# A change to a kernel

A Trainium2 kernel in raw Bass. Each change is traced through the code before it is run; then its result is given, and at the end why.

## The inputs

From the reference program:

~~~python
D_MODEL = 1024
BATCH = 1
SEQ = 256
DEPTH = 2
N_A_LAYERS = DEPTH // 2
N_B_LAYERS = DEPTH - N_A_LAYERS
EPS = 1e-6
PLE_DIM = 256
D_FF = ((8 * D_MODEL // 3 + 255) // 256) * 256
A_KEY_DIM = 128
A_HEADS = D_MODEL // A_KEY_DIM
A_VAL_DIM = D_MODEL // A_HEADS
A_WIDTH = A_HEADS * A_KEY_DIM
A_CHUNK = 64
B_HEADS = 16
B_NOPE = 128
B_ROPE = 64
B_VDIM = 128
B_Q_LORA = 512
B_KV_LORA = 256
Q_BLOCK = 128
ROPE_THETA = 10000.0
HEAD_DIM = 64
MOBA_HEADS = D_MODEL // (2 * HEAD_DIM)
NSA_HEADS = D_MODEL // (2 * HEAD_DIM)
NSA_KV_GROUPS = 2
NSA_HPG = NSA_HEADS // NSA_KV_GROUPS
MOBA_BLOCK = 256
MOBA_TOPK = 3
CMP_LEN = 32
CMP_STRIDE = 16
SLC_BLOCK = 64
SLC_TOPN = 16
WINDOW = 512
Q_CHUNK = 128
RMS_EPS = 1e-6
NEG = -1e9
FORCE_BONUS = 1e4
MOBA_W = MOBA_HEADS * HEAD_DIM
NSA_W = NSA_HEADS * HEAD_DIM
KV_W = NSA_KV_GROUPS * HEAD_DIM
SPLITS = [MOBA_W] * 4 + [NSA_W] + [KV_W] * 6 + [3 * NSA_HEADS] + [NSA_W]
D_IN = sum(SPLITS)
_drawn_inputs = setup_inputs
def setup_inputs(seed=0):
    out = dict(first_inputs(seed))
    for name, value in second_inputs(seed + 1).items():
        if name != "x":
            out[name + "_2"] = value
    return out
def setup_inputs(seed=0):
    import zlib
    import numpy as np
    out = dict(_drawn_inputs(seed))
    spreads = {}
    factors = {'a_out_gain': 4.461,
     'kv_norm_in': 8.0,
     'kv_latent_norm': 8.0,
     'b_q_norm': 8.0,
     'b_ada_2': 2.849,
     'pe_k_2': 8.0}
    for name, (base, spread) in spreads.items():
        noise = np.random.default_rng([zlib.crc32(name.encode()), seed]).standard_normal(out[name].shape)
        drawn = base * np.exp(spread * noise) if base else spread * noise
        out[name] = __import__('jax').numpy.asarray(drawn.astype(out[name].dtype))
    for name, factor in factors.items():
        out[name] = (out[name] * factor).astype(out[name].dtype)
    return out
~~~

## The kernel

This version passes the check below. Parts that the changes do not touch are left out, as marked.

~~~python
import numpy as np
import concourse.bass as bass
from concourse import mybir
F32 = mybir.dt.float32
F32R = mybir.dt.float32r
BF16 = mybir.dt.bfloat16
I32 = mybir.dt.int32
U32 = mybir.dt.uint32
ACT = mybir.ActivationFunctionType
ALU = mybir.AluOpType
AX = mybir.AxisListType
P = 128
T = 256
TB = T // P
D = 1024
KD = D // P
# ... lines 17 to 22 left out
HC = CH // 2
NRAW = 2
NSLOT = 4
AHEAD = NSLOT - 1
# ... lines 27 to 32 left out
NOPE, ROPE, VDIM = 128, 64, 128
SCALE_B = float((NOPE + ROPE) ** -0.5)
HEADS_C = 8
DH = 64
GROUPS = 2
# ... lines 38 to 44 stand in the diff
C_CMPD, C_CMPM, C_ROWV, C_FREQ, C_SIGN, C_SWAP, C_LVL = 1152, 1182, 1212, 1214, 1215, 1216, 1344
C_HALF = C_LVL + P // 2 * len(LEVELS)
C_N = C_HALF + 2
def shape_constants():
# ... lines 49 to 59 left out
    for b in range(TB):
        d = (b * P + p)[:, None] - (np.arange(CMP_T) * 16 + 31)[None, :]
        c[:, C_CMPD + b * CMP_T:C_CMPD + (b + 1) * CMP_T] = np.maximum(d, 0)
        c[:, C_CMPM + b * CMP_T:C_CMPM + (b + 1) * CMP_T] = np.where(d >= 0, 0.0, NEG)
# ... lines 64 to 76 left out
        self.at, self.count, self.last = at, {}, None
    def __call__(self, sem, name=None, by=1):
        n = self.count.get(sem.name, 0) + by
        self.count[sem.name] = n
        self.last = (sem, n)
# ... lines 82 to 86 left out
        self.last = (sem, self.count[sem.name])
def chunk_table():
    first, n = {}, 0
    sizes = []
    for f, after in ((0, [("hgrn", 16), ("aout", 4)]), (1, [("ple0", 5), ("kvd", 2)]),
                     (2, [("dq", 2), ("kvup", 4), ("uq", 8), ("bout", 8)]), (3, [("ple1", 5)])):
        sizes += [(f"in{f}", 2 * PAIRS), (f"out{f}", PAIRS)] + after
    for l in range(2):
        sizes += [(f"win{l}", 16), (f"wout{l}", 4)]
    for name, size in sizes:
        first[name] = n
        n += size
    return first, n
def build(nc, io, known):
    at = {}
    first, n_chunks = chunk_table()
    used = {first["kvd"] + 1: (HC, 0)}
    parts = {first["kvd"] + 1: (2, 0)}
# ... lines 105 to 112 stand in the diff
        landings.append([(landings[c - NRAW][h] if c >= NRAW else 0) + parts.get(c, (1, 1))[h] for h in range(2)])
    names = ["x_landed", "ident_landed", "const_landed", "gains_landed", "others_landed", "ple_landed", "cmp_landed", "out_landed", "landed00", "landed01", "landed10", "landed11",
             "hi_ready", "lo_ready", "pe_groups", "act_steps", "dve_steps", "pool_steps",
             "gate_scaled", "up_scaled", "silu_ready", "hidden_ready", "hidden_hi", "hidden_lo", "mod_landed0", "mod_landed1", "mod_steps"]
    sem = {n: nc.alloc_semaphore(n) for n in names}
    landed = [[sem[f"landed{r}{h}"] for h in range(2)] for r in range(NRAW)]
    hi_ready, lo_ready, pe_groups = sem["hi_ready"], sem["lo_ready"], sem["pe_groups"]
    act_steps, dve_steps, pool_steps = sem["act_steps"], sem["dve_steps"], sem["pool_steps"]
    gate_scaled, up_scaled, silu_ready = sem["gate_scaled"], sem["up_scaled"], sem["silu_ready"]
    hidden_ready, hidden_hi, hidden_lo = sem["hidden_ready"], sem["hidden_hi"], sem["hidden_lo"]
    def when(name):
        s, n = known[name] if known else ("pe_groups", 1)
        return sem[s], n
# ... lines 126 to 141 left out
    const = fixed("const", [P, C_N])
# ... lines 143 to 156 left out
    small = fixed("small", [P, 64])
# ... lines 158 to 258 left out
    ksd = place("ksd", [P, GROUPS, T])
    kwd = place("kwd", [P, GROUPS, T])
    y_at = posn[0]
    vmt = place("vmt", [P, TB, HEADS_C, DH])
    vst = place("vst", [P, TB, GROUPS, DH])
    vwt = place("vwt", [P, TB, GROUPS, DH])
    zm = place("zm", [P, 4, T])
    zn = place("zn", [P, 4, T])
    kcz = place("kcz", [P, GROUPS, 2, 16])
    vcz = place("vcz", [P, 2, DH])
    gates = place("gates", [P, TB, 24])
    cbias = place("cbias", [P, TB, HEADS_C, 16], BF16)
    ghr = place("ghr", [DH, P])
# ... lines 272 to 274 left out
    gh = place("gh", [DH, 64])
    gx = place("gx", [DH, 64])
    wc2 = place("wc2", [DH, 3, DH])
    temp_at = posn[0]
    kA = place("kA", [P, 4, T])
    win = place("win", [P, 2, 16, 2 * CMP_T])
    wc1 = place("wc1", [P, 2, 16, DH])
# ... lines 282 to 295 left out
    gates_f = place("gates_f", [24, T])
# ... lines 297 to 299 left out
    bank = [twin[i // 2][:, i % 2, :] for i in range(8)]
    ident = const[:, C_IDENT:C_IDENT + P]
# ... lines 302 to 319 left out
    def two(ap):
        return ap.rearrange("p (a n) -> p a n", a=2)
    def f32(ap):
        return ap.bitcast(F32)
    def half_columns(c, h):
        return slice(HC * h, HC * h + (used[c][h] or 8)) if c in used else slice(HC * h, HC * (h + 1))
    def slot(w, c, k):
        rows, cols = k
# ... lines 328 to 334 stand in the diff
    block_ctx = nc.Block()
    block = block_ctx.__enter__()
    @block.sync
    def _(sp):
# ... lines 339 to 341 left out
        def load(c, k, src):
            r, n = k
            if c in used:
                half_free(c, 1)
                dst = w_raw[:, c % NRAW, 0:r * n].rearrange("p (k n) -> p k n", k=r)
                sp.dma_start(dst, src.rearrange("(k p) n -> p k n", p=P)).then_inc(landed[c % NRAW][0], 16)
                return
            for h in range(2):
                load_half(c, h, r, src[r // 2 * P * h:r // 2 * P * (h + 1), :])
        def load_half(c, h, r, src, i2=0):
            half_free(c, h, i2)
            sp.dma_start(w_raw[:, c % NRAW, HC * h:HC * (h + 1)].rearrange("p (k n) -> p k n", k=r // 2),
                         src.rearrange("(k p) n -> p k n", p=P)).then_inc(landed[c % NRAW][h], 16)
# ... lines 355 to 404 left out
        for u in range(8):
            c = first["uq"] + u
            half_free(c, 1)
            for at_, width in ((0, NOPE), (NOPE, ROPE)):
                for h in range(2):
                    src = io["b_w_uq"][0][:, (2 * u + h) * (NOPE + ROPE) + at_:(2 * u + h) * (NOPE + ROPE) + at_ + width]
                    col = 2 * at_ + h * width
                    sp.dma_start(w_raw[:, c % NRAW, 0:4 * 384].rearrange("p (k n) -> p k n", k=4)[:, :, col:col + width],
                                 src.rearrange("(k p) n -> p k n", p=P)).then_inc(landed[c % NRAW][0], 16)
# ... lines 414 to 436 left out
    def _(pool):
        did = Steps(at)
# ... lines 439 to 464 left out
        def reduce_angles():
# ... lines 466 to 468 left out
            src = ang
            for part in (part1, part2, part3):
# ... lines 471 to 473 left out
                G.tensor_tensor(red[:, :], mag[:, :], src[:, :], ALU.add).then_inc(*did(pool_steps))
                src = red
# ... lines 476 to 525 left out
        G.tensor_scalar(sin[:, :], sin[:, :], const[:, C_SIGN:C_SIGN + 1], None, ALU.mult).then_inc(*did(pool_steps, "rope"))
# ... lines 527 to 542 left out
        for l in range(2):
            pool.wait_ge(*when(("x", 9 + l, 3)))
            for z in (kcz, ghr):
                last = nc.gpsimd.memset(z[tuple(slice(None) for _ in z.shape)], 0.0).then_inc(*did(pool_steps))
            nc.gpsimd.memset(small[:, 32:33], 0.0).then_inc(*did(pool_steps, ("zeros", l)))
            for kv, name in enumerate(("ck", "cv")):
                pool.dma_start(wc1[:, kv, :, :], io[f"w_{name}1_2"][l].rearrange("(r p) e -> p r e", p=P)).then_inc(sem["cmp_landed"], 16)
                for n in ((0, 1), (2,))[kv]:
                    pool.dma_start(wc2[:, n, :], io[f"w_{name}2_2"][l]).then_inc(sem["cmp_landed"], 16)
# ... lines 552 to 555 left out
    def _(act):
        did = Steps(at)
        A = nc.scalar.activation
        others = [(pos_i[0:1, :], io["positions"]), (vrow1[0:88, :], io["rows1"]), (vrow2[0:64, :], io["rows2"])]
        act.dma_start(const[:, 0:P], io["consts"][:, 0:P]).then_inc(sem["ident_landed"], 16)
        act.dma_start(vrow0[0:103, :], io["rows0"]).then_inc(sem["gains_landed"], 16)
        def load_others():
            for dst, src in others:
                act.dma_start(dst, src).then_inc(sem["others_landed"], 16)
        def load_late(q):
            if q == 3:
                return
            act.dma_start(const[:, P:], io["consts"][:, P:]).then_inc(sem["const_landed"], 16)
            for l in range(2):
                act.dma_start(ptok[:, l, :, :], io["p"][l, 0].rearrange("(b p) n -> p b n", p=P)).then_inc(sem["ple_landed"], 16)
        def hi(c, it=None, halves=(0, 1)):
            if c >= n_chunks:
                return
            i2 = 0 if it is None else 32 * it
            i4 = 0 if it is None else 4 * it
            for h in halves:
                act.wait_ge(landed[c % NRAW][h], 16 * landings[c][h] + i2)
                if c >= NSLOT and h == 0:
                    act.wait_ge(pe_groups, when(("chunk", c - NSLOT))[1] + i4)
                cols = half_columns(c, h)
                A(w_hi[:, c % NSLOT, cols], w_raw[:, c % NRAW, cols], ACT.Copy).then_inc(*did(hi_ready))
        def high(nu, v, gain, m, xh=xh):
            act.wait_ge(*when(("x", v, m)))
            for k in (2 * m, 2 * m + 1):
                A(xh[:, k, :], X[:, k, :], ACT.Copy, scale=gain(k)).then_inc(*did(act_steps, ("xh", nu, k)))
# ... lines 586 to 606 left out
        def ffn(f, nu, v, gain, s, free, late=(), aside=None, before_out=None, summed=False):
# ... lines 608 to 610 left out
            def pair(c, p, it=None):
# ... lines 612 to 620 left out
                A(hh[:, k, :], hid_t[:, p % 2, :, :], ACT.Copy).then_inc(*did(hidden_hi))
            def first_pair():
# ... lines 623 to 630 left out
                A(hh[:, 0:2, :], hid_t[:, 0, :, :], ACT.Copy).then_inc(*did(hidden_hi))
# ... lines 632 to 653 left out
        def aside():
            act.wait_ge(*when("lb_shift"))
            A(small[:, 16:32], small[:, 0:16], ACT.Exp).then_inc(*did(act_steps, "lb_exp"))
# ... lines 657 to 660 left out
        c0 = first["hgrn"]
# ... lines 662 to 702 left out
        for m in range(4):
# ... lines 704 to 707 left out
            A(hg_oh[:, 2 * m:2 * m + 2, :], hg_b[:, 2 * m:2 * m + 2, :], ACT.Copy).then_inc(*did(act_steps, ("oh", m)))
        for j in range(3):
            hi(first["aout"] + j + AHEAD)
        def embedding(l, q):
            if q == 1:
                act.wait_ge(*when(("pt", l)))
                A(pth[:, :, :], pt[:, :, :], ACT.Copy).then_inc(*did(act_steps, ("pth", l)))
# ... lines 715 to 752 left out
        def latent_split(q):
# ... lines 754 to 756 left out
            else:
                act.wait_ge(*when("ckn"))
                A(ckh[:, :, :], ck[:, :, :], ACT.Copy).then_inc(*did(act_steps, "ckh"))
        ffn(2, 6, 4, g_norm(1, 0), 4, ("chunk", first["kvd"] - 1), (), latent_squares, latent_split, True)
        norm(7, 5, g_norm(1, 1), 5, ("chunk", first["out2"] - 1), [first["dq"] - 1 + AHEAD])
        c0 = first["dq"]
# ... lines 763 to 769 left out
        for u in range(4):
            hi(first["kvup"] + u + AHEAD)
            for b in range(TB):
                act.wait_ge(*when(("v", u, b)))
                A(vb[:, b, 512 * u:512 * u + 512], bank[4 * (u % 2) + 2 + b][:, :], ACT.Copy).then_inc(*did(act_steps, ("vb", u, b)))
# ... lines 775 to 777 left out
            if u == 1:
                for j in range(4):
                    act.wait_ge(*when(("cqn", j)))
                    A(cqh[:, j, :], cq[:, j, :], ACT.Copy).then_inc(*did(act_steps, ("cqh", j)))
        for u in range(8 - AHEAD):
            hi(first["uq"] + u + AHEAD)
        def exps(item, b0, s, nm, den):
# ... lines 785 to 788 left out
            for h in range(2):
                for t in range(TB):
                    n = (t + 1) * P
                    if item[0] == "c":
                        src = bank[b0 + h][:, t * P:t * P + n]
                    else:
                        src = bank[b0 + t][:, h * n:(h + 1) * n]
                    A(s[:, h, t * P:t * P + n], src, ACT.Exp, bias=nm[:, 2 * t + h:2 * t + h + 1],
                      accum_out=den[:, 2 * t + h:2 * t + h + 1]).then_inc(*did(act_steps, ("exps", item)))
        def probs_t(item, buf):
            act.wait_ge(*when(("pt", item)))
            A(buf[:, :, :], twin[2][:, :, 0:3 * P], ACT.Copy).then_inc(*did(act_steps, ("ptcopy", item)))
        for i in range(8):
# ... lines 802 to 804 left out
            if i >= 2:
                act.wait_ge(*when(("ob", i - 2)))
                A(oh[:, 2 * (i - 2):2 * (i - 2) + 2, :], two(bank[6 + i % 2][:, :]), ACT.Copy).then_inc(*did(act_steps, ("oh", "b", i - 2)))
            hi(first["bout"] + i // 2, None, [i % 2])
        probs_t(("b", 7), ptB[:, 1])
        for i in (6, 7):
            act.wait_ge(*when(("ob", i)))
            A(oh[:, 2 * i:2 * i + 2, :], two(bank[6 + i % 2][:, :]), ACT.Copy).then_inc(*did(act_steps, ("oh", "b", i)))
# ... lines 813 to 826 left out
        for l in range(2):
            nu, v, s = 10 + 2 * l, 9 + l, 9 + 2 * l
            if l:
                squares(v, s)
                hi(first["win1"] + 1)
            for k in range(KD):
                act.wait_ge(*when(("xn", l, k)))
                A(xh[:, k, :], sq[:, k, :], ACT.Identity, bias=mods[:, l, k:k + 1]).then_inc(*did(act_steps, ("xh", nu, k)))
            c0 = first[f"win{l}"]
# ... lines 836 to 846 stand in the diff
                    A(z[:, 2 * j:2 * j + 2, :], two(bank[n % 8][:, :]), ACT.Silu).then_inc(*did(act_steps, ("z", l, n)))
# ... lines 848 to 855 stand in the diff
                    return probs_t(item, ptC[:, i % 2])
                act.wait_ge(*when(("pt", item)))
                A(ptK[:, :], bank[4][:, 0:T], ACT.Copy).then_inc(*did(act_steps, ("ptcopy", item)))
            def y_hi(i):
                kind, m, start, stop = ITEMS[i]
                if stop:
                    k = m if kind == "moba" else 4 + m
                    act.wait_ge(*when(("y", l, k)))
                    A(xh[:, k, :], yC[:, k % 2, :], ACT.Copy).then_inc(*did(act_steps, ("yh", l, k)))
            for i, (kind, m, start, stop) in enumerate(ITEMS):
                if kind == "cmp":
                    act.wait_ge(*when(("max", ("c", l, i))))
# ... lines 868 to 875 stand in the diff
                    y_hi(i - 3)
            tail(len(ITEMS) - 1)
            for i in range(len(ITEMS) - 3, len(ITEMS)):
                y_hi(i)
            s += 1
            for j in range(4):
                act.wait_ge(*when(("wout", l, j)))
                A(sq[:, 2 * j:2 * j + 2, :], two(bank[j][:, :]), ACT.Square).then_inc(*did(act_steps, ("sq", s, j)))
            root(s)
            hi(first[f"wout{l}"] + 4)
        for m in range(4):
            act.wait_ge(*when(("xout", m)))
            A(otok[:, :, T * m:T * m + T], two(bank[m][:, :]), ACT.Copy).then_inc(*did(act_steps, ("otok", m)))
    @block.tensor
    def _(pe):
        did = Steps(at)
        mm = nc.tensor.matmul
        release = {}
        def take(b):
            if b in release:
                pe.wait_ge(*when(release[b]))
# ... lines 897 to 933 left out
        def columns(c, b, xs, waits, name, tiles=2, kd=KD, width=256):
# ... lines 935 to 946 left out
        def tokens(c, b, xs, name, cols, kd=KD, width=256):
# ... lines 948 to 1045 left out
        nc.tensor.transpose(bank[4][:, 0:103], vrow0[0:103, :], ident[0:103, 0:103]).then_inc(*did(pe_groups, ("cols", 0)))
        release[4] = ("col", 0)
        pe.wait_ge(*when("memsets"))
        def aside():
            pe.wait_ge(sem["others_landed"], 16 * 3)
            for n, (rows_, cnt) in ((1, (vrow1, 88)), (2, (vrow2, 64))):
                nc.tensor.transpose(bank[4 + n][:, 0:cnt], rows_[0:cnt, :], ident[0:cnt, 0:cnt]).then_inc(*did(pe_groups, ("cols", n)))
                release[4 + n] = ("col", n)
        def positions():
            take(7)
            pe.wait_ge(*when("pos_f"))
            mm(bank[7][:, 0:T], ones[0:1, :], turns[0:1, :], start=True, stop=True).then_inc(*did(pe_groups, "pos"))
            release[7] = "ang0"
        ffn(0, 0, 0, aside)
        c0 = first["hgrn"]
        for j in range(4):
            columns(c0 + j, 4 + j, xs, xwait(1) if j == 0 else None, ("pf", j))
# ... lines 1063 to 1073 left out
        release[3] = "rst_copy"
# ... lines 1075 to 1127 left out
        for m in range(4):
            take(m)
            pe.wait_ge(*when(("osq", m)))
            mm(bank[m][:, :], ones[:, :], sq[:, 2 * m:2 * m + 2, :].rearrange("p a n -> p (a n)"), start=True, stop=True).then_inc(*did(pe_groups, ("osum", m)))
            release[m] = ("oln", m)
        columns(c0 + 15, 0, xs, None, ("pg", 3))
        release[0] = ("g", 3)
# ... lines 1135 to 1171 left out
        release[4] = "ck"
# ... lines 1173 to 1178 left out
        release[5] = "kr"
        sums(4)
        def latent_sums():
# ... lines 1182 to 1189 left out
            mm(bank[3][:, 0:T], const[:, C_PERM:C_PERM + P], kr[:, :], start=True, stop=True).then_inc(*did(pe_groups, "krswap"))
# ... lines 1191 to 1227 left out
        def swap(u):
# ... lines 1229 to 1231 left out
            mm(bank[b][:, 0:T], const[:, C_PERM:C_PERM + P], qraw[:, u % 2, :], start=True, stop=True).then_inc(*did(pe_groups, ("qswap", u)))
# ... lines 1233 to 1292 left out
        c0 = first["bout"]
        def bout(q):
# ... lines 1295 to 1297 left out
            pe.wait_ge(lo_ready, 2 * (c0 + q + 1))
# ... lines 1299 to 1306 left out
            if q < 7:
                last.then_inc(*did(pe_groups, ("chunk", c0 + q)))
# ... lines 1309 to 1322 left out
        at[("chunk", c0 + 7)] = at[("bout", 3)]
# ... lines 1324 to 1331 left out
            sums_pair(9, m, sq_f)
        release[sums_bank(9)] = "mean_f"
        for l in range(2):
            nu, v, s = 10 + 2 * l, 9 + l, 9 + 2 * l
# ... lines 1336 to 1342 stand in the diff
                    columns(c, b, xs, xwait(nu) if n == 0 else None, key)
                    release[b] = ("z", l, n) if name[0] == "z" else ("proj", l, n)
                elif name in ("vm", "vsvw"):
                    tokens(c, b, xs, key, slice(0, 256))
                    release[b] = ("proj", l, n)
                elif name == "gl":
# ... lines 1349 to 1352 left out
                        last = three(bank[b][0:24, 0:T], [a[:, k, :] for a in w], [a[:, k, :] for a in xs], k == 0, k == KD - 1)
                    last.then_inc(*did(pe_groups, key))
                    at[("chunk", c)] = at[key]
                    release[b] = ("gates_f", l)
# ... lines 1357 to 1399 stand in the diff
                    for t in range(TB):
                        for mk in range(4):
                            col = t * P + 32 * mk
                            last = mm(bank[b0][:, col:col + 32].rearrange("p (h n) -> p h n", h=2)[:, :, 0:CMP_T], qs[:, mk, t * P:(t + 1) * P],
                                      kcz[:, mk // 2, :, 0:CMP_T], start=False, stop=(t == 1 and mk == 3), skip_group_check=True)
# ... lines 1405 to 1407 left out
                keys = {"moba": km[:, m], "slc": ksd[:, g], "win": kwd[:, g]}[kind]
                for h in range(2):
                    take(b0 + h)
                for t in range(TB):
                    for h in range(2):
                        rows_ = slice(h * DH, (h + 1) * DH)
                        mm(bank[b0 + h][:, t * P:t * P + (t + 1) * P], q[rows_, m, t * P:(t + 1) * P], keys[rows_, 0:(t + 1) * P],
                           start=(t == 0), stop=False, skip_group_check=True)
                for t in range(TB):
# ... lines 1417 to 1422 left out
            def transposes_c(i):
                item = ("c", l, i)
                if ITEMS[i][0] != "cmp":
# ... lines 1426 to 1428 left out
                for t in range(TB):
                    last = nc.tensor.transpose(bank[4][:, t * P:(t + 1) * P], sC[:, i % 3, 0, t * P:(t + 1) * P], ident)
                release[4] = ("ptcopy", item)
                last.then_inc(*did(pe_groups, ("pt", item)))
            def values_c(i):
                kind, m, start, stop = ITEMS[i]
                if kind == "cmp":
                    return
                g = m // 2
                k = m if kind == "moba" else 4 + m
                b = 6 + k % 2
# ... lines 1440 to 1445 stand in the diff
                        rows_, cols = slice(h * DH, (h + 1) * DH), slice(t * P, T)
                        last = mm(bank[b][rows_, cols], v, ptC[:, i % 2, h, t * T:T + t * P], start=(start and t == 0), stop=(kind == "moba" and t == 1), skip_group_check=True)
                if kind == "slc":
                    rows_ = slice(32 * m, 32 * m + 32)
                    last = mm(bank[b][:, 0:T], vcz[rows_, :, :].rearrange("p h d -> p (h d)"), ptK[rows_, :], start=False, stop=True, skip_group_check=True)
# ... lines 1451 to 1453 left out
            def wout(k):
                pe.wait_ge(*when(("yl", l, k)))
                for j in range(4):
                    c = first[f"wout{l}"] + j
# ... lines 1458 to 1461 left out
                    for i in range(2):
                        last = three(bank[j][:, i * T:(i + 1) * T], [a[:, k, i * P:(i + 1) * P] for a in w],
                                     [a[:, k, :] for a in xs], k == 0 and i == 0, k == KD - 1, True)
                    if k == KD - 1:
# ... lines 1466 to 1472 stand in the diff
                if i + 2 < n_items:
                    scores_c(i + 2)
                if i == n_items - 1:
                    wout(0)
                if i >= 1:
                    values_c(i - 1)
                if i == n_items - 1:
                    wout(1)
                transposes_c(i)
            wout(2)
            wout(3)
            values_c(n_items - 1)
            for k in range(4, KD):
                wout(k)
# ... lines 1487 to 1497 left out
    def _(dve):
        did = Steps(at)
        V = nc.vector
        def lo(c, it=None, halves=(0, 1)):
            if c >= n_chunks:
                return
            for h in halves:
                dve.wait_ge(hi_ready, 2 * c + h + 1 + (0 if it is None else 8 * it))
                cols = half_columns(c, h)
                V.tensor_tensor(w_lo[:, c % NSLOT, cols], w_raw[:, c % NRAW, cols], f32(w_hi[:, c % NSLOT, cols]), ALU.subtract).then_inc(*did(lo_ready))
# ... lines 1508 to 1534 left out
        def modulate(f, k, part, it=None):
# ... lines 1536 to 1619 left out
        V.memset(small[:, 50:51], 0.0).then_inc(*did(gate_scaled))
        V.memset(small[:, 51:52], 0.0).then_inc(*did(up_scaled))
        dve.wait_ge(*when(("cols", 0)))
        V.tensor_copy(col0[:, 0:103], bank[4][:, 0:103]).then_inc(*did(dve_steps, ("col", 0)))
        def aside():
            dve.wait_ge(sem["others_landed"], 16 * 3)
            V.tensor_copy(turns[0:1, :], pos_i[0:1, :]).then_inc(*did(dve_steps, "pos_f"))
            V.tensor_copy(ident_bf[:, :], ident).then_inc(*did(dve_steps))
# ... lines 1628 to 1630 left out
            V.tensor_max(small[:, 32:40], col0[:, 64:72], col0[:, 72:80]).then_inc(*did(dve_steps))
            dve.wait_ge(*did.last)
            V.tensor_tensor(two(small[:, 0:16]), two(col0[:, 64:80]), rep(small[:, 32:40], 2), ALU.subtract).then_inc(*did(dve_steps, "lb_shift"))
            dve.wait_ge(*when("lb_exp"))
            V.tensor_tensor(small[:, 32:40], small[:, 16:24], small[:, 24:32], ALU.add).then_inc(*did(dve_steps))
            dve.wait_ge(*did.last)
            V.reciprocal(small[:, 40:48], small[:, 32:40]).then_inc(*did(dve_steps))
            dve.wait_ge(*did.last)
            V.tensor_tensor(lb[:, :], small[:, 16:24], small[:, 40:48], ALU.mult).then_inc(*did(dve_steps))
            dve.wait_ge(*did.last)
            V.tensor_scalar(oml[:, :], lb[:, :], -1.0, 1.0, ALU.mult, ALU.add).then_inc(*did(dve_steps, "lb"))
        def angles():
            dve.wait_ge(*when("pos"))
            V.tensor_scalar(ang[:, :], bank[7][:, 0:T], const[:, C_FREQ:C_FREQ + 1], None, ALU.mult).then_inc(*did(dve_steps, "ang0"))
        ffn(0, 0, 0, g_norm(0, 0), 0, range(1, AHEAD), aside)
        c0 = first["hgrn"]
# ... lines 1647 to 1665 left out
        V.tensor_copy(caus_bf[:, :], const[:, C_CAUS:C_CAUS + P]).then_inc(*did(dve_steps))
        modulation(0)
        lo(c0 + 7 + AHEAD)
        for h in range(HEADS_A):
            dve.wait_ge(*when(("ln", h)))
            V.tensor_tensor_scan(hg_b[:, h, :], const[:, C_RESET:C_RESET + T], hg_a[:, h, :], 0.0, ALU.mult, ALU.add).then_inc(*did(dve_steps, "scans"))
# ... lines 1672 to 1683 left out
        for m in range(4):
            dve.wait_ge(*when(("diag", m)))
            V.tensor_tensor(diag_view(m), bank[m][:, :].rearrange("p (h t n) -> p h t n", h=2, t=2),
                            rep(rep(ident, 2), 2), ALU.mult).then_inc(*did(dve_steps, ("diag_in", m)))
        factors(0)
        def merge(n, only=None):
# ... lines 1690 to 1800 left out
        def latent_split(q):
# ... lines 1802 to 1813 left out
            for h in range(2):
                rows_ = slice(h * ROPE, (h + 1) * ROPE)
                V.tensor_tensor(krz[rows_, h, :], kr_t[rows_, 0, :], kr_t[rows_, 1, :], ALU.add).then_inc(*did(dve_steps))
# ... lines 1817 to 1906 left out
        for l in range(2):
# ... lines 1908 to 1925 left out
            if l:
                lo(first["win1"] + 1)
                lo(first["win1"] + 2)
# ... lines 1929 to 1931 left out
                return float(2.0 ** (-8.0 * (h + 1) / HEADS_C))
            for h in range(HEADS_C):
                V.scalar_tensor_tensor(bias[:, h, :], const[:, C_DIST:C_DIST + T], -slope(h), const[:, C_DMASK:C_DMASK + T], ALU.mult, ALU.add).then_inc(*did(dve_steps))
                V.scalar_tensor_tensor(cbias[:, :, h, 0:CMP_T], two(const[:, C_CMPD:C_CMPD + 2 * CMP_T]), -slope(h),
# ... lines 1936 to 1944 stand in the diff
                if name in ("qm", "qn"):
                    dve.wait_ge(*when(key))
                    q = qm if name == "qm" else qs
                    V.tensor_scalar(q[:, 2 * j:2 * j + 2, :], src, float(DH ** -0.5), None, ALU.mult).then_inc(*did(dve_steps, done))
                elif name == "km":
                    dve.wait_ge(*when(key))
                    V.tensor_copy(km[:, 2 * j:2 * j + 2, :], src).then_inc(*did(dve_steps, done))
                elif name == "vm":
                    dve.wait_ge(*when(key))
                    V.tensor_copy(vmt[:, :, 4 * j:4 * j + 4, :], src.rearrange("p t (h d) -> p t h d", d=DH)).then_inc(*did(dve_steps, done))
                elif name == "kcvc":
                    dve.wait_ge(*when(key))
                    V.tensor_copy(kA[:, 0:2, :], src).then_inc(*did(dve_steps, ("kA", l, 0)))
                    at[done] = at[("kA", l, 0)]
                elif name == "kskw":
# ... lines 1960 to 1970 stand in the diff
                        V.tensor_copy(kc2[0:DH, :, g, :], low[0:DH, :, :]).then_inc(*did(dve_steps))
                        V.tensor_copy(kc2[DH:P, :, g, 0:T - 1], high[DH:P, :, 1:T]).then_inc(*did(dve_steps, ("kB_used", l, 0)))
                    dve.wait_ge(*did.last)
                    for kv in range(2):
                        pe_col = col2[:, 32 * kv + 16 * l:32 * kv + 16 * l + 16]
                        for g in range(GROUPS):
                            for a in range(2):
# ... lines 1978 to 1990 stand in the diff
                              rep(gh[:, 30 + 15 * g:45 + 15 * g], 4)).then_inc(*did(dve_steps, ("ghr", l)))
# ... lines 1992 to 2002 stand in the diff
                dve.wait_ge(*when(("s", item, 1)))
                if ITEMS[i][0] != "cmp":
                    for t in range(TB):
                        V.tensor_reduce(nm[:, 2 * t:2 * t + 2], twin[i % 2][:, :, t * P:t * P + (t + 1) * P], AX.X, ALU.max, negate=True).then_inc(*did(dve_steps, ("max", item)))
                    return
                rows16 = bank[2 * (i % 2)][:, 0:T].rearrange("p (a n) -> p a n", n=16)
                nm16 = nmK[:, :, :].rearrange("p t h -> p (t h)")
                V.tensor_reduce(nm16, rows16, AX.X, ALU.max, negate=True).then_inc(*did(dve_steps))
                dve.wait_ge(*did.last)
                dve.wait_ge(*when(("pt", ("c", l, i - 3))))
                V.tensor_tensor(s_[:, 0, 0:T].rearrange("p (a n) -> p a n", n=16), rows16, nm16.unsqueeze(2).to_broadcast([P, 16, 16]), ALU.add).then_inc(*did(dve_steps, ("max", item)))
            def weigh_c(i):
                kind, m, _, _ = ITEMS[i]
                item = ("c", l, i)
                gates4 = gates[:, :, :].rearrange("p t (h b) -> p t h b", b=3)
                s_, den, rd = sC[:, i % 3], denC[:, i % 3], rdC[:, i % 3]
                dve.wait_ge(*when(("exps", item)))
                if kind == "cmp":
                    s16 = s_[:, 0, 0:T].rearrange("p (a n) -> p a n", n=16)
                    V.tensor_reduce(nmK[:, :, :].rearrange("p t h -> p (t h)"), s16, AX.X, ALU.add).then_inc(*did(dve_steps))
                    dve.wait_ge(*did.last)
                    V.reciprocal(rdK[:, :, :], nmK[:, :, :]).then_inc(*did(dve_steps))
                    dve.wait_ge(*did.last)
                    V.tensor_tensor(rdK[:, :, :], rdK[:, :, :], const[:, C_ROWV:C_ROWV + 2].unsqueeze(2).to_broadcast([P, 2, HEADS_C]), ALU.mult).then_inc(*did(dve_steps))
                    dve.wait_ge(*did.last)
                    V.tensor_tensor(rdK[:, :, :], rdK[:, :, :], gates4[:, :, :, 0], ALU.mult).then_inc(*did(dve_steps))
                    dve.wait_ge(*did.last)
                    V.tensor_tensor(s16, s16, rdK[:, :, :].rearrange("p t h -> p (t h)").unsqueeze(2).to_broadcast([P, 16, 16]), ALU.mult).then_inc(*did(dve_steps, ("probs", item)))
                    return
                V.reciprocal(rd[:, :], den[:, :]).then_inc(*did(dve_steps))
                if kind != "moba":
                    dve.wait_ge(*did.last)
                    branch = {"slc": 1, "win": 2}[kind]
                    V.tensor_tensor(two(rd[:, :]), two(rd[:, :]), gates4[:, :, 2 * m:2 * m + 2, branch], ALU.mult).then_inc(*did(dve_steps))
                dve.wait_ge(*did.last)
                scale(item, s_, rd)
            def gated(i):
                kind, m, _, stop = ITEMS[i]
                if stop:
                    k = m if kind == "moba" else 4 + m
                    z = (zm if kind == "moba" else zn)[:, m, :]
                    dve.wait_ge(*when(("oc", l, i)))
                    dve.wait_ge(*did.last)
                    V.tensor_tensor(yC[:, k % 2, :], bank[6 + k % 2][:, 0:T], z, ALU.mult).then_inc(*did(dve_steps, ("y", l, k)))
            def gated_lo(i):
                kind, m, _, stop = ITEMS[i]
                if stop:
# ... lines 2050 to 2068 stand in the diff
                gated_lo(i)
            for j in range(4):
                dve.wait_ge(*when(("sq", s + 1, j)))
                for k in (2 * j, 2 * j + 1):
                    V.tensor_scalar(y2[:, k, :], bank[j][:, k % 2 * T:(k % 2 + 1) * T], gpost[:, k:k + 1], None, ALU.mult).then_inc(*did(dve_steps, ("y2", l, j)))
            inv(s + 1)
            for j in range(4):
                pair_ = slice(2 * j, 2 * j + 2)
# ... lines 2077 to 2082 left out
            lo(first[f"wout{l}"] + 4)
# ... lines 2084 to 2095 left out
def kernel(**inputs):
# ... lines 2097 to 2100 left out
    def program(known):
        nc = _bacc.Bacc("TRN2", target_bir_lowering=False, num_devices=1)
        io = {n[3:]: nc.dram_tensor(n, a.shape, _mybir.dt.from_np(a.dtype), kind="ExternalInput").ap() for n, a in arrays.items()}
        io["out"] = nc.dram_tensor("out_0", (1, T, D), _mybir.dt.float32, kind="ExternalOutput").ap()
# ... lines 2105 to 2109 left out
~~~

## The check

Each version is built for the chip and then run in the instruction-level simulator with its race detector on. The run must end, and the outputs must be finite and agree with the reference within bounds. A version can fail by a data race, a semaphore race, a deadlock, NaN or inf, wrong values, a read of memory that it has not written, or a refusal by the build. The simulator fills memory that was never written with NaN and refuses most reads of bytes that still belong to an earlier tile.

## Change 1, to the kernel above

~~~diff
--- before.py
+++ after.py
@@ -38,7 +38,6 @@
 CMP_T = 15
 OFF = dict(qm=0, km=512, vm=1024, zm=1536, qn=2048, kcvc=2560, ks=2816, vs=2944, kw=3072, vw=3200, gl=3328, zn=3352)
 FOLDED = (0, 1, 2, 3, 5, 6, 7)
-FIRST_HALF = 4
 OPERAND_STEP = 448
 LEVELS = [64, 32, 16, 8, 4, 2, 1]
 C_IDENT, C_PERM, C_CAUS, C_DIST, C_DMASK, C_RESET = 0, 128, 256, 384, 640, 896
@@ -105,8 +104,8 @@
     for u in range(8):
         used[first["uq"] + u], parts[first["uq"] + u] = (HC, 4 * 2 * (NOPE + ROPE) - HC), (4, 0)
     for l in range(2):
-        used[first[f"win{l}"] + 13], parts[first[f"win{l}"] + 13] = (KD * 24, 0), (1, 0)
-        for n in (11, 12):
+        used[first[f"win{l}"] + 14], parts[first[f"win{l}"] + 14] = (KD * 24, 0), (1, 0)
+        for n in (11, 15):
             parts[first[f"win{l}"] + n] = (2, 2)
     landings = []
     for c in range(n_chunks):
@@ -328,7 +327,7 @@
         return w[:, c % NSLOT, 0:rows * cols].rearrange("p (k n) -> p k n", k=rows)
     WIN = ([("qm", j) for j in range(2)] + [("km", j) for j in range(2)] + [("vm", j) for j in range(2)]
            + [("zm", j) for j in range(2)] + [("qn", j) for j in range(2)]
-           + [("kcvc", 0), ("kskw", 0), ("vsvw", 0), ("gl", 0)] + [("zn", j) for j in range(2)])
+           + [("kcvc", 0), ("kskw", 0)] + [("zn", j) for j in range(2)] + [("gl", 0), ("vsvw", 0)])
     ITEMS = [("moba", m, True, True) for m in range(4)] + [("cmp", 0, False, False)]
     for m in range(4):
         ITEMS += [("win", m, True, False), ("slc", m, False, True)]
@@ -836,11 +835,11 @@
             if l:
                 hi(c0 + 2)
             for n, (name, j) in enumerate(WIN):
-                if n + AHEAD < 16:
+                if n < 15:
                     hi(c0 + n + AHEAD)
-                if n == 15:
-                    act.wait_ge(*when(("gates_t", l)))
-                    A(gates[:, :, :], two(bank[5][:, 0:64])[:, :, 0:24], ACT.Copy).then_inc(*did(act_steps, ("gates", l)))
+                if name == "gl":
+                    act.wait_ge(*when(("hid", l)))
+                    A(gh[:, 0:60], bank[3][0:DH, 0:60], ACT.Gelu_apprx_tanh).then_inc(*did(act_steps, ("gelu", l)))
                 if name in ("zm", "zn"):
                     act.wait_ge(*when(("win", l, n)))
                     z = zm if name == "zm" else zn
@@ -848,8 +847,8 @@
                 if name == "gl":
                     act.wait_ge(*when(("win", l, n)))
                     A(gates_f[:, :], bank[n % 8][0:24, 0:T], ACT.Sigmoid).then_inc(*did(act_steps, ("gates_f", l)))
-            act.wait_ge(*when(("hid", l)))
-            A(gh[:, 0:60], bank[0][0:DH, 0:60], ACT.Gelu_apprx_tanh).then_inc(*did(act_steps, ("gelu", l)))
+            act.wait_ge(*when(("gates_t", l)))
+            A(gates[:, :, :], two(bank[5][:, 0:64])[:, :, 0:24], ACT.Copy).then_inc(*did(act_steps, ("gates", l)))
             def tail(i):
                 item = ("c", l, i)
                 if ITEMS[i][0] != "cmp":
@@ -868,8 +867,10 @@
                     A(sC[:, i % 3, 0, 0:T], sC[:, i % 3, 0, 0:T], ACT.Exp).then_inc(*did(act_steps, ("exps", ("c", l, i))))
                 else:
                     exps(("c", l, i), 2 * (i % 2), sC[:, i % 3], nmC[:, i % 3], denC[:, i % 3])
-                if FIRST_HALF <= i < FIRST_HALF + 8:
-                    hi(first[f"wout{l}"] + (i - FIRST_HALF) // 2, None, [(i - FIRST_HALF) % 2])
+                if i == 0:
+                    hi(first[f"wout{l}"] + 2)
+                elif i < 3:
+                    hi(first[f"wout{l}"] + 3, None, [i - 1])
                 if i >= 1:
                     tail(i - 1)
                 if i >= 3:
@@ -1336,7 +1337,7 @@
             if l:
                 sums(s)
             c0 = first[f"win{l}"]
-            for n, (name, j) in enumerate(WIN):
+            def project(n, name, j):
                 c, b = c0 + n, n % 8
                 key = ("win", l, n)
                 if name in ("qm", "km", "qn", "zm", "zn"):
@@ -1357,43 +1358,46 @@
                 elif name in ("kcvc", "kskw"):
                     columns(c, b, xs, None, key)
                     release[b] = ("proj", l, n)
-                if n == 14:
-                    take(5)
-                    for t in range(TB):
-                        last = nc.tensor.transpose(bank[5][:, 32 * t:32 * t + 24], gates_f[0:24, t * P:(t + 1) * P], ident[0:24, 0:24])
-                    last.then_inc(*did(pe_groups, ("gates_t", l)))
-                    release[5] = ("gates", l)
-                if name in ("kskw", "gl"):
+                if (name, j) in (("kskw", 0), ("zn", 0)):
                     half_ = 0 if name == "kskw" else 1
                     take(half_)
                     pe.wait_ge(*when(("kA", l, half_)))
                     mm(bank[half_][:, :], const[:, C_SWAP:C_SWAP + P], kA[:, 2 * half_:2 * half_ + 2, :].rearrange("p a n -> p (a n)"),
                        start=True, stop=True).then_inc(*did(pe_groups, ("kB", l, half_)))
                     release[half_] = ("kB_used", l, half_)
-            take(0)
-            pe.wait_ge(sem["cmp_landed"], 80 * (l + 1))
-            for kv in range(2):
-                pe.wait_ge(*when(("windows", l, kv)))
-                for r in range(16):
-                    last = mm(bank[0][0:DH, 30 * kv:30 * kv + 30], wc1[:, kv, r, :], win[:, kv, r, :], start=(r == 0), stop=(r == 15))
-            last.then_inc(*did(pe_groups, ("hid", l)))
-            release[0] = ("gelu", l)
-            take(1)
-            pe.wait_ge(*when(("gelu", l)))
-            mm(bank[1][:, 0:30], wc2[:, 0:2, :].rearrange("p a n -> p (a n)"), gh[:, 0:30], start=True, stop=True).then_inc(*did(pe_groups, ("kcmp", l)))
-            release[1] = ("kcz", l)
-            take(2)
-            pe.wait_ge(*when(("ghr", l)))
-            mm(bank[2][:, 0:DH], ghr[:, :], wc2[:, 2, :], start=True, stop=True).then_inc(*did(pe_groups, ("vcmp", l)))
-            release[2] = ("vcz", l)
+            def compress_hidden():
+                take(3)
+                pe.wait_ge(sem["cmp_landed"], 80 * (l + 1))
+                for kv in range(2):
+                    pe.wait_ge(*when(("windows", l, kv)))
+                    for r in range(16):
+                        last = mm(bank[3][0:DH, 30 * kv:30 * kv + 30], wc1[:, kv, r, :], win[:, kv, r, :], start=(r == 0), stop=(r == 15))
+                last.then_inc(*did(pe_groups, ("hid", l)))
+                release[3] = ("gelu", l)
+            def compressed():
+                take(2)
+                pe.wait_ge(*when(("gelu", l)))
+                mm(bank[2][:, 0:30], wc2[:, 0:2, :].rearrange("p a n -> p (a n)"), gh[:, 0:30], start=True, stop=True).then_inc(*did(pe_groups, ("kcmp", l)))
+                release[2] = ("kcz", l)
+                take(3)
+                pe.wait_ge(*when(("ghr", l)))
+                mm(bank[3][:, 0:DH], ghr[:, :], wc2[:, 2, :], start=True, stop=True).then_inc(*did(pe_groups, ("vcmp", l)))
+                release[3] = ("vcz", l)
+            def gates_over():
+                    take(5)
+                    for t in range(TB):
+                        last = nc.tensor.transpose(bank[5][:, 32 * t:32 * t + 24], gates_f[0:24, t * P:(t + 1) * P], ident[0:24, 0:24])
+                    last.then_inc(*did(pe_groups, ("gates_t", l)))
+                    release[5] = ("gates", l)
             def scores_c(i):
                 kind, m, _, _ = ITEMS[i]
                 g = m // 2
                 q = qm if kind == "moba" else qs
                 b0 = 2 * (i % 2)
                 if i == 0:
-                    pe.wait_ge(*when(("attn", l)))
-                    pe.wait_ge(*when(("z", l, 15)))
+                    pe.wait_ge(*when(("kB_used", l, 1)))
+                if i == ITEMS.index(next(it for it in ITEMS if it[0] == "cmp")):
+                    pe.wait_ge(*when(("kcz", l)))
                 if kind == "cmp":
                     take(b0)
                     mm(bank[b0][:, 0:T], ident_bf[:, :], cbias[:, :, :, :].rearrange("p t h n -> p (t h n)"), start=True, stop=False, skip_group_check=True)
@@ -1440,6 +1444,9 @@
                 pe.wait_ge(*when(("ptcopy", ("c", l, i))))
                 if start:
                     take(b)
+                if (kind, m) == ("win", 0):
+                    pe.wait_ge(*when(("proj", l, 15)))
+                    pe.wait_ge(*when(("vcz", l)))
                 for t in range(TB):
                     for h in range(2):
                         v = {"moba": vmt[:, t, 2 * m + h, :], "slc": vst[:, t, g, :], "win": vwt[:, t, g, :]}[kind]
@@ -1466,7 +1473,14 @@
                         last.then_inc(*did(pe_groups, ("wout", l, j)))
                         at[("chunk", c)] = at[("wout", l, j)]
                         release[j] = ("y2", l, j)
+            for n, (name, j) in enumerate(WIN[:15]):
+                project(n, name, j)
+                if (name, j) == ("zn", 1):
+                    compress_hidden()
+            compressed()
             scores_c(0)
+            gates_over()
+            project(15, *WIN[15])
             scores_c(1)
             n_items = len(ITEMS)
             for i in range(n_items):
@@ -1936,9 +1950,8 @@
                                        two(const[:, C_CMPM:C_CMPM + 2 * CMP_T]), ALU.mult, ALU.add).then_inc(*did(dve_steps))
             V.memset(cbias[:, :, :, CMP_T:16], NEG).then_inc(*did(dve_steps))
             c0 = first[f"win{l}"]
-            for n, (name, j) in enumerate(WIN):
-                if n + AHEAD < 16:
-                    lo(c0 + n + AHEAD)
+            for n, (name, j) in enumerate(WIN[:15]):
+                lo(c0 + n + AHEAD)
                 b = n % 8
                 key, done = ("win", l, n), ("proj", l, n)
                 src = two(bank[b][:, :])
@@ -1960,11 +1973,7 @@
                     dve.wait_ge(*when(key))
                     V.tensor_copy(kA[:, 2:4, :], src).then_inc(*did(dve_steps, ("kA", l, 1)))
                     at[done] = at[("kA", l, 1)]
-                elif name == "vsvw":
-                    dve.wait_ge(*when(key))
-                    for which, v in enumerate((vst, vwt)):
-                        V.tensor_copy(v[:, :, :, :], src[:, :, which * P:(which + 1) * P].rearrange("p t (g d) -> p t g d", g=GROUPS)).then_inc(*did(dve_steps, done))
-                if name == "vsvw":
+                if name == "kskw":
                     dve.wait_ge(*when(("kB", l, 0)))
                     kB = two(bank[0][:, :])
                     for g, low, high in ((0, kA[:, 0:2, :], kB), (1, kB, kA[:, 0:2, :])):
@@ -1978,13 +1987,14 @@
                                 toks = kc2[:, kv, g, 16 * a:16 * a + 240].rearrange("p (t r two) -> p t r two", r=8, two=2)[:, :, :, 0]
                                 dst = win[:, kv, 8 * a:8 * a + 8, CMP_T * g:CMP_T * (g + 1)].rearrange("p r t -> p t r")
                                 V.tensor_tensor(dst, toks, rep(pe_col[:, 8 * a:8 * a + 8], CMP_T), ALU.add).then_inc(*did(dve_steps, ("windows", l, kv)))
-            dve.wait_ge(*when(("kB", l, 1)))
-            for which, kd in ((0, ksd), (1, kwd)):
-                here, there = kA[:, 2 + which, :], bank[1][:, which * T:(which + 1) * T]
-                for g in range(GROUPS):
-                    for h in range(2):
-                        rows_ = slice(h * DH, (h + 1) * DH)
-                        V.tensor_copy(kd[rows_, g, :], (here if g == h else there)[rows_, :]).then_inc(*did(dve_steps, ("kB_used", l, 1)))
+                if (name, j) == ("zn", 0):
+                    dve.wait_ge(*when(("kB", l, 1)))
+                    for which, kd in ((0, ksd), (1, kwd)):
+                        here, there = kA[:, 2 + which, :], bank[1][:, which * T:(which + 1) * T]
+                        for g in range(GROUPS):
+                            for h in range(2):
+                                rows_ = slice(h * DH, (h + 1) * DH)
+                                V.tensor_copy(kd[rows_, g, :], (here if g == h else there)[rows_, :]).then_inc(*did(dve_steps, ("kB_used", l, 1)))
             dve.wait_ge(*when(("gelu", l)))
             for g in range(GROUPS):
                 V.tensor_copy(ghr[:, 64 * g:64 * g + 64].rearrange("p (a n) -> p a n", n=16)[:, :, 0:CMP_T],
@@ -1992,11 +2002,10 @@
             dve.wait_ge(*when(("kcmp", l)))
             for h in range(2):
                 rows_ = slice(h * DH, (h + 1) * DH)
-                V.tensor_copy(kcz[rows_, :, h, 0:CMP_T], bank[1][rows_, 0:30].rearrange("p (g t) -> p g t", g=GROUPS)).then_inc(*did(dve_steps, ("kcz", l)))
+                V.tensor_copy(kcz[rows_, :, h, 0:CMP_T], bank[2][rows_, 0:30].rearrange("p (g t) -> p g t", g=GROUPS)).then_inc(*did(dve_steps, ("kcz", l)))
             dve.wait_ge(*when(("vcmp", l)))
             for h in range(2):
-                V.tensor_scalar(vcz[:, h, :], bank[2][:, 0:DH], const[:, C_HALF + h:C_HALF + h + 1], None, ALU.mult).then_inc(*did(dve_steps, ("vcz", l)))
-            nc.vector.memset(small[:, 48:49], 0.0).then_inc(*did(dve_steps, ("attn", l)))
+                V.tensor_scalar(vcz[:, h, :], bank[3][:, 0:DH], const[:, C_HALF + h:C_HALF + h + 1], None, ALU.mult).then_inc(*did(dve_steps, ("vcz", l)))
             def maxima_c(i):
                 s_, nm = sC[:, i % 3], nmC[:, i % 3]
                 item = ("c", l, i)
@@ -2050,19 +2059,27 @@
                     k = m if kind == "moba" else 4 + m
                     dve.wait_ge(*when(("yh", l, k)))
                     V.tensor_tensor(xl[:, k, :], yC[:, k % 2, :], f32(xh[:, k, :]), ALU.subtract).then_inc(*did(dve_steps, ("yl", l, k)))
+            maxima_c(0)
+            lo(first[f"wout{l}"] + 2)
+            weigh_c(0)
+            key, done, src = ("win", l, 15), ("proj", l, 15), two(bank[7][:, :])
+            dve.wait_ge(*when(key))
+            for which, v in enumerate((vst, vwt)):
+                V.tensor_copy(v[:, :, :, :], src[:, :, which * P:(which + 1) * P].rearrange("p t (g d) -> p t g d", g=GROUPS)).then_inc(*did(dve_steps, done))
             dve.wait_ge(*when(("gates", l)))
-            maxima_c(0)
+            dve.wait_ge(*when(("z", l, 13)))
             maxima_c(1)
             for i in range(len(ITEMS)):
-                weigh_c(i)
+                if i:
+                    weigh_c(i)
                 if i >= 2:
                     gated(i - 2)
                 if i + 2 < len(ITEMS):
                     maxima_c(i + 2)
                 if i >= 3:
                     gated_lo(i - 3)
-                if FIRST_HALF <= i < FIRST_HALF + 8:
-                    lo(first[f"wout{l}"] + (i - FIRST_HALF) // 2, None, [(i - FIRST_HALF) % 2])
+                if 1 <= i < 3:
+                    lo(first[f"wout{l}"] + 3, None, [i - 1])
             gated(len(ITEMS) - 2)
             gated(len(ITEMS) - 1)
             for i in range(len(ITEMS) - 3, len(ITEMS)):
~~~

### Trace

1. The diff, in order.
- `FIRST_HALF` is removed.
- `used`/`parts`: the short chunk of `win{l}` moves from 13 to 14, and the (2, 2) parts from (11, 12) to (11, 15).
- `WIN`: `zn` goes to n = 12, 13, `gl` to 14, `vsvw` to 15.
- ACT loop: `hi` runs for n < 15, the Gelu moves to `gl` and reads bank 3, and the `gates` copy follows the loop.
- ACT attention: `hi` of wout chunk 2 at i = 0, and of chunk 3's halves at i = 1, 2.
- PE: the loop body becomes `project`. kB half 1 follows ("zn", 0). `compress_hidden` uses bank 3, `compressed` banks 2 and 3, `gates_over` bank 5.
- PE `scores_c`: waits on `kB_used` 1 and on `kcz`; `values_c`: waits on `proj` 15 and `vcz`.
- PE driver: project 0..14, compress, scores 0, gates, project 15, scores 1.
- DVE: loop over `WIN[:15]`, kB consumers moved, banks 2 and 3 for `kcz`/`vcz`, `attn` dropped, `vsvw` copied after `weigh_c(0)`, then waits on `gates` and `z` 13.

2. Chunk indices. `gl` is n = 14 and its short `used` entry is 14; `vsvw` is n = 15 with parts (2, 2), and `kskw` stays at 11. Both tables agree with `WIN`. The SP load loop for these chunks is left out.

3. Weight ring. `hi(c0+n+3)` for n = 0..14 covers c0+3..c0+17, so wout chunks 0 and 1 are included. i = 0 adds c0+18, i = 1 and i = 2 add the halves of c0+19. DVE does `lo` of the same chunks in the same order: n up to 14, then `lo(wout+2)`, then the two halves. The count `2 * c + h + 1` keeps step. The slot wait for c0+17 is chunk c0+13, already issued on PE; c0+18 waits on chunk c0+14, and c0+19 on c0+15. Both precede `scores_c(1)` on PE. The next call, `hi(wout+4)`, continues at c0+20, so none is skipped.

4. Could the new order deadlock? At ACT n = 14, `hi(c0+17)` comes before the wait on `hid`. PE issues `hid` after project 13, needing `windows`, which DVE makes at n = 11 after kB 0. kB 0 needs `kA` 0 from n = 10. kB 1 follows project 12, and `kA` 1 comes from n = 11. Then ACT does `gelu`, `gates_f`, and waits on `gates_t`; PE reaches `gates_over` after `compressed` and `scores_c(0)`, which need `gelu`, `ghr` or earlier steps only. DVE goes `ghr`, `kcz`, `vcz`, `maxima_c(0)`, then `lo(wout+2)`, which needs ACT's `exps` 0 and `hi` 18. No cycle appears.

5. PSUM banks of the compression. `compress_hidden` takes bank 3, whose release is `("proj", l, 11)`. `compressed` takes bank 2 with release `("proj", l, 10)`, aliased to `kA` 0. Then bank 3 waits on `gelu`, its reader. `scores_c(1)` takes 2 and 3 and so waits on `kcz` and `vcz`. `scores_c(0)` takes 0 and 1 under the two `kB_used` names. Every reader of these four banks is covered.

6. Do the attention operands still have their writers ordered after `attn` is gone? `qm`, `km` and `bias` are DVE writes before `kB_used` 1 in `dve_steps`. `kcz` is waited on before the cmp item. `vst`, `vwt` and `vcz` are waited on at ("win", 0). `zm` and `zn` are consumed by DVE after `z` 13. DVE consumes `gates` after its own wait. These close.

7. `gates_over` is the remaining consumer. Its lines are
`take(5)`
`nc.tensor.transpose(bank[5][:, 32 * t:32 * t + 24], gates_f[0:24, ...], ident[0:24, 0:24])`.
It reads SBUF `gates_f`, which ACT writes with the Sigmoid incrementing `("gates_f", l)`. What orders that write before this read?

8. In the earlier kernel `gl` was n = 13, so b = 13 % 8 = 5 and `release[5] = ("gates_f", l)`. The block `if n == 14: take(5)` therefore waited on `gates_f`, both for the bank and for the data. Now `gl` is n = 14, b = 6, so that name sits in `release[6]`. n = 13 is `zn` 1, so `release[5]` is `("z", l, 13)`. The new `take(5)` waits on ACT's Silu of n = 13, an earlier act_steps value.

9. Could another PE wait cover it? The ACT order is `z` 13, `hi(c0+17)`, `gelu`, wait on `win` 14, `gates_f`. After project 14, PE waits on:
- `("proj", l, 10)`, then `gelu`, one step before `gates_f`;
- `gelu` again by `take(3)`, and `ghr`, which DVE produces after waiting on `gelu`;
- `kB_used` 1 and `kB_used` 0, DVE steps older than `gelu`;
- `("z", l, 13)`.
None reaches an act_steps value at or above `gates_f`, directly or through DVE. DVE's newest ACT wait before `ghr` is `gelu`; its `lo(c0+17)` waits on `hi_ready` posted earlier still. The omitted tail of `scores_c` prints no such wait, and nothing there had any reason to carry one.

10. `take(6)`, the first wait that would cover `gates_f`, comes only in `values_c(0)`, after `gates_over`. The engines are independent and synchronise only through semaphores, as the Trainium skill's overview states, so PE may transpose `gates_f` while the Sigmoid is still writing. The time spent in `compressed` and the first scores probably lets the Sigmoid finish first, so values may come out right, but the order is not established. It occurs in layer 0 and again in layer 1.

11. Remaining places. The bank 5 write itself is safe behind `z` 13, and ACT's `gates` copy waits on `gates_t`. `project(15)` takes bank 7 after `z` 7, and the DVE copy waits on its key. Bank 6 is protected by `take(6)` in `values_c`. Bank 4 is held by `z` 12. These add no fault.

12. Weighing: the ring, the banks and the queue orders hold, and no deadlock is seen. The fault is the lost wait between ACT's write of `gates_f` and PE's transposes, an unordered read-after-write on SBUF that a race detector should report in layer 0 whatever the timing. The forecast is a data race.

Verdict before the run: it fails with a data race (chance of passing: 4 in 100).

### Result

The version failed with a data race.

~~~text
RaceCondition: Single-core race (core 0)
WRITE(gates_f_172) without proper synchronization with prior op READ(gates_f_172) which is PE instruction #9956, but this WRITE is only synchronized with PE instructions through #9945.
Prior Instruction I-10534 :  PE Matmult wait:S[act_steps]>=268 out=[dt.float32@twin2_set+512:[[1024, 128], [1, 24]]] in=[dt.float32@const_57_set:[[1794, 24], [1, 24]], dt.float32@gates_f_172_set:[[256, 24], [1, 128]]] start_tensor_calc=True stop_tensor_calc=True is_transpose=True tile_size=(32, 128) tile_position=(0, 0) 
Current Instruction I-2877 : ACT Activation wait:S[pe_groups]>=341 out=[dt.float32@gates_f_172_set:[[256, 24], [1, 256]]] in=[dt.float32@twin3_set:[[1024, 24], [1, 256]], 0, 1, 0] func=ActivationFunctionType.Sigmoid  update:S[act_steps]++1
~~~

## Trying a fix

Steps 7 to 9 found this fault. The prior PE transpose into bank 5, #9956, waits only for `act_steps` 268, the Silu of n = 13; the current ACT Sigmoid on `gates_f` waits for `pe_groups` 341 and is synchronized with PE only through #9945.

~~~diff
--- before.py
+++ after.py
@@ -1386,4 +1386,5 @@
             def gates_over():
                     take(5)
+                    pe.wait_ge(*when(("gates_f", l)))
                     for t in range(TB):
                         last = nc.tensor.transpose(bank[5][:, 32 * t:32 * t + 24], gates_f[0:24, t * P:(t + 1) * P], ident[0:24, 0:24])
~~~

The wait names the Sigmoid itself, so both transposes follow its write in each layer. It cannot deadlock: ACT reaches that Sigmoid after `hid` and `win` 14, both posted earlier by PE. No increment or buffer changes, so no count moves. The remaining risk is a second fault behind this one, likely in unprinted aliases of the scratch tiles or in the SP load order, since `attn` no longer separates the phases. Chance of passing: 84 in 100.

The patched version passed the check.

The pass confirms in the simulator that waiting on `("gates_f", l)` puts both transposes after the Sigmoid in each layer, and that no second fault appeared. It shows nothing of a chip, on which the patched version was not run. The patch cures the fault and keeps the whole change. The aliases and load order in the forecast were guesses at left-out lines.

## Why change 1 failed

The rule, from the Trainium skill's overview, is that the engines run in parallel and synchronise only through semaphores. Before the change `gl` used bank 5, so the one `take(5)` ordered both the bank and the data in `gates_f`; the move split the two, and no wait was left for the data. A chip could be harmed too: PE could transpose old or partly written gates, giving wrong gate values without an error (not run).

The trace in hindsight. The forecast before the run was right, for the real cause. Steps 8 and 9 decided it.

Step 10 is false twice. "`take(6)`, the first wait that would cover `gates_f`": in `values_c(0)` the printed `ptcopy` wait stands before that take, and is a later ACT step. "probably lets the Sigmoid finish first": the message records, for the simulated run, the transpose's READ as prior to the Sigmoid's WRITE.

Step 2 left the chunk loads unseen, and step 9 guessed at the omitted tail of `scores_c`. The race confirms that no wait there covered the pair. The patched version's pass supports the simulator side of steps 3 to 6.

To carry over. When reordering a list whose index selects PSUM banks, check each bank wait that also ordered an SBUF operand: after the move it may name a different producer, so the operand's own producer needs to be traced to a wait.
